# A transformer block with dilated attention, spatial gating and a feed-forward layer

A Trainium2 kernel in Tile, and a series of changes to it. Each change is traced through the code, then its result is given.

The kernel computes one block for 256 tokens: attention and a spatially gated branch, a gated merge, a layer norm, a squared-ReLU feed-forward layer and a second layer norm. Weights arrive as chunks in three `raw` buffers, and `emit_splits` divides each into pieces whose float32r `hi` and `lo` parts go into `w2` tiles under tags taken from the list `free`. A Python list of steps runs the weight matmuls piece by piece into the six PSUM banks of `ps`, the work between steps uses the two of `psx`, and `run_step` returns a piece's tag to `free` when its last use has been issued. Attention, spatial gating and most of the norm work are hung on chosen steps through `at`, and results are evacuated by the Scalar and Vector engines, with one square root chain on `nc.gpsimd` at the end. `manual_schedule` keeps the written order, semaphores follow from the tile accesses, and a tile whose tag has one slot waits for the release of the tag's previous tile.

## The inputs

The reference program's inputs, by name, type and shape:

~~~text
x: float32 [1, 256, 2048]
w_in: float32 [1, 2048, 9216]
rel_bias: float32 [32, 8]
ln_v_gain: float32 [1, 1024]
ln_v_bias: float32 [1, 1024]
w_spatial: float32 [1, 8, 128, 128]
b_spatial: float32 [1, 8, 128]
w_proj_a: float32 [1, 1024, 2048]
w_proj_b: float32 [1, 1024, 2048]
w_out: float32 [1, 2048, 2048]
ln1_gain: float32 [1, 2048]
ln1_bias: float32 [1, 2048]
w_ff1: float32 [1, 2048, 8192]
b_ff1: float32 [1, 8192]
w_ff2: float32 [1, 8192, 2048]
b_ff2: float32 [1, 2048]
ln2_gain: float32 [1, 2048]
ln2_bias: float32 [1, 2048]
~~~

## The kernel

This version passes the check below.

~~~python
import math
from contextlib import ExitStack
import numpy as np
import concourse.bass as bass
import concourse.tile as tile
from concourse import mybir
from concourse.masks import make_identity
from concourse._compat import with_exitstack
F32 = mybir.dt.float32
F32R = mybir.dt.float32r
I32 = mybir.dt.int32
AF = mybir.ActivationFunctionType
ALU = mybir.AluOpType
AX = mybir.AxisListType
P = 128
S = 256
NT = S // P
D = 2048
H = 8
DH = 128
DA = H * DH
G = 8
DB = G * 128
FF = 4 * D
CW = 512
KC = 4
KH = 2
NRAW = 3
RING = tuple(f"R{i}" for i in range(6))
LOOK = len(RING) - 1
NCT = CW // P
WARM = 6
NBUCKET = 32
MAXDIST = 2048
ALPHA = 2.0 ** 0.25
EPS = 1e-5
NEG = -1e30
SCALE = DH ** -0.5
PATTERNS = ((128, 1), (512, 4), (2048, 16))
MAGIC = 0x5F3759DF
def shape_constants():
    m = np.arange(384)
    n = 255 - m
    nf = np.maximum(n, 1).astype(np.float32)
    ex = NBUCKET // 2
    large = ex + (np.log(nf / np.float32(ex)) / np.float32(math.log(MAXDIST / ex))
                  * np.float32(NBUCKET - ex)).astype(np.int32)
    bucket = np.where(n < ex, np.maximum(n, 0), np.minimum(large, NBUCKET - 1))
    def count(k):
        return sum(((k >= 0) & (k % d == 0) & (k <= w)).astype(np.float32) for w, d in PATTERNS)
    oh = np.zeros((P, 384), np.float32)
    oh[bucket, m] = 1.0
    oh[NBUCKET] = np.where(count(n) > 0, 0.0, NEG)
    mult = count(128 + np.arange(P)[:, None] - np.arange(256)[None, :])
    return oh, mult.astype(np.float32)
@with_exitstack
def block_kernel(ctx: ExitStack, tc: tile.TileContext, xT, x, w_in, rel_bias, lnv_g, lnv_b, wsT, b_sp,
                 w_pa, w_pb, w_out, ln1_g, ln1_b, ln1_gT, ln1_bT, w_ff1, b_ff1, w_ff2, b_ff2, ln2_g, ln2_b,
                 c_oh, c_mult, out):
    nc = tc.nc
    big = ctx.enter_context(tc.tile_pool(name="big", bufs=1))
    raws = ctx.enter_context(tc.tile_pool(name="raws", bufs=NRAW))
    work = ctx.enter_context(tc.tile_pool(name="work", bufs=2))
    small = ctx.enter_context(tc.tile_pool(name="small", bufs=2))
    dram = ctx.enter_context(tc.tile_pool(name="dram", bufs=1, space=bass.MemoryType.DRAM))
    ps = ctx.enter_context(tc.tile_pool(name="ps", bufs=6, space=bass.MemoryType.PSUM))
    psx = ctx.enter_context(tc.tile_pool(name="psx", bufs=2, space=bass.MemoryType.PSUM))
    ctx.enter_context(tc.manual_schedule())
    def f32(ap):
        return ap.bitcast(F32)
    def bcast(src, n, off=0):
        return bass.AP(tensor=src.tensor, offset=src.offset + off, ap=[[0, P], [1, n]])
    def hilo(hi, lo, src):
        nc.scalar.activation(hi, src, AF.Copy)
        nc.vector.tensor_tensor(lo, src, f32(hi), op=ALU.subtract)
    chunks, pieces, steps = [], [], []
    raw_t, load_with, split_with, load_post = {}, {}, {}, {}
    free = []
    state = dict(split=0)
    class Group:
        def __init__(self, src, col, nk, act, mode, evac, row=0, tags=(), sub=None, after=None):
            self.src, self.col, self.nk, self.act, self.mode, self.evac = src, col, nk, act, mode, evac
            self.row, self.tags, self.sub, self.after = row, tags, sub or nc.vector, after
            self.p = {}
    def add_pieces(g, sizes=None, cs=None):
        out = []
        for c in cs or range(g.nk // KC):
            r0 = g.row + c * KC * P
            chunks.append(g.src[r0:r0 + KC * P, g.col:g.col + CW].rearrange("(k p) n -> p k n", p=P))
            k0 = 0
            for n in (sizes or {}).get(c, (KH,) * (KC // KH)):
                out.append(len(pieces))
                pieces.append(dict(g=g, chunk=len(chunks) - 1, k0=k0, k=c * KC + k0, n=n, last=k0 + n == KC, uses=0))
                k0 += n
        return out
    def add_step(piece, part, first=False, last=False):
        pieces[piece]["uses"] += 1
        steps.append((piece, part, first, last))
        return len(steps) - 1
    def add_group(g, sizes=None):
        hs = add_pieces(g, sizes)
        for h in hs:
            add_step(h, "all", h == hs[0], h == hs[-1])
    def issue_load(j):
        if j >= len(chunks):
            return
        raw_t[j] = raws.tile([P, KC, CW], F32, name="raw")
        parts = [(h["k0"], h["n"]) for h in pieces if h["chunk"] == j] if j < 4 else [(0, KC)]
        for k0, n in parts:
            nc.sync.dma_start(raw_t[j][:, k0:k0 + n, :], chunks[j][:, k0:k0 + n, :])
            if j in load_with:
                load_with[j](k0, n)
    def emit_splits():
        while state["split"] < len(pieces):
            h = pieces[state["split"]]
            tags = h["g"].tags
            tag = next((t for t in free if t in tags), None) or next((t for t in free if t in RING), None)
            if tag is None:
                return
            free.remove(tag)
            if h["chunk"] in split_with:
                split_with[h["chunk"]](h["k0"], h["n"])
            n = h["n"]
            t = big.tile([P, 2, KH, CW], F32R, name="w2", tag=tag)
            h["tag"], h["hi"], h["lo"] = tag, t[:, 0, :n, :], t[:, 1, :n, :]
            sl = raw_t[h["chunk"]][:, h["k0"]:h["k0"] + n, :]
            if h["g"].sub is nc.gpsimd:
                nc.vector.tensor_copy(h["hi"], sl)
            else:
                nc.scalar.activation(h["hi"], sl, AF.Copy)
            h["g"].sub.tensor_tensor(h["lo"], sl, f32(h["hi"]), op=ALU.subtract)
            state["split"] += 1
            if h["last"]:
                issue_load(h["chunk"] + NRAW)
                for f in load_post.pop(h["chunk"], []):
                    f()
    def bank(g, i):
        if i not in g.p:
            g.p[i] = ps.tile([P, CW], F32, name="mm")
        return g.p[i]
    def run_step(s):
        piece, part, first, last = steps[s]
        h = pieces[piece]
        g, n, k0 = h["g"], h["n"], h["k"]
        hi, lo = h["hi"], h["lo"]
        if g.mode == "as":
            toks = range(NT) if part == "all" else [part]
            if n == 1:
                ps_ = [bank(g, i) for i in toks]
                av = g.act(k0)
                a = [[av[:, e * S + i * P:e * S + (i + 1) * P] for e in range(2)] for i in toks]
                for i in toks:
                    nc.tensor.matmul(ps_[i], a[i][0], hi[:, 0], start=first, stop=False)
                    nc.tensor.matmul(ps_[i], a[i][1], hi[:, 0], start=False, stop=False)
                for i in toks:
                    nc.tensor.matmul(ps_[i], a[i][0], lo[:, 0], start=False, stop=False)
            for i in toks if n > 1 else ():
                t, cs = (i[0], slice(i[1] * S, (i[1] + 1) * S)) if isinstance(i, tuple) else (i, slice(0, CW))
                p = bank(g, i)[:, cs]
                for kk in range(n):
                    av = g.act(k0 + kk)
                    ah, al = av[:, t * P:(t + 1) * P], av[:, S + t * P:S + (t + 1) * P]
                    nc.tensor.matmul(p, ah, hi[:, kk, cs], start=first and kk == 0, stop=False)
                    nc.tensor.matmul(p, ah, lo[:, kk, cs], start=False, stop=False)
                    nc.tensor.matmul(p, al, hi[:, kk, cs], start=False, stop=last and kk == n - 1)
        else:
            toks = {"lo01": (0, 1), "lo23": (2, 3)}.get(part, range(NCT))
            for ot in toks:
                p = bank(g, ot)
                ws_ = slice(ot * P, (ot + 1) * P)
                for kk in range(n):
                    av = g.act(k0 + kk)
                    st, en = first and kk == 0, last and kk == n - 1
                    if part == "all":
                        nc.tensor.matmul(p, hi[:, kk, ws_], av, start=st, stop=False)
                    if part in ("all", "lo01", "lo23"):
                        nc.tensor.matmul(p[:, :S], lo[:, kk, ws_], av[:, :S], start=False, stop=en)
                    if part in (0, 1):
                        ts = slice(part * P, (part + 1) * P)
                        nc.tensor.matmul(p.rearrange("p (a t) -> p a t", a=2)[:, :, ts], hi[:, kk, ws_],
                                         av.rearrange("p (a t) -> p a t", a=2)[:, :, ts], start=st, stop=False)
        h["uses"] -= 1
        if h["uses"] == 0:
            free.append(h["tag"])
        if last:
            for i in toks:
                g.evac(i, g.p.pop(i))
            if g.after and not g.p:
                g.after()
    later, rounds = [], []
    def halves(p, bias=None):
        t = work.tile([P, S], F32, name="half", tag="half", bufs=3)
        if bias is None:
            nc.scalar.activation(t, p[:, S:], AF.Copy)
        else:
            nc.scalar.activation(t, p[:, S:], AF.Identity, bias=bias)
        s = work.tile([P, S], F32, name="sum", tag="sum", bufs=7)
        nc.vector.tensor_tensor(s, p[:, :S], t, op=ALU.add)
        return s
    def quads(name, tags):
        return [big.tile([P, 4, 2 * S], F32R, name=f"{name}{i}", tag=t) for i, t in enumerate(tags)]
    xs = quads("xs", [f"S1{i}" for i in range(4)])
    qT = big.tile([P, H, S], F32, name="qT", tag="A0")
    kT = big.tile([P, H, S], F32, name="kT", tag="A1")
    vN = big.tile([P, NT, DA], F32, name="vN", tag="A2")
    Bt = big.tile([P, H, S], F32, name="Bt", tag="A3")
    attnT = quads("attnT", ["A4", "A5"])
    vb = big.tile([P, NT, DB], F32, name="vb", tag="S5")
    lnv = big.tile([P, 2, DB], F32, name="lnv", tag="S6")
    wb = big.tile([P, 2, G, P], F32, name="wb", tag="W")
    ws, bsp = wb[:, 0], wb[:, 1]
    mult = big.tile([P, S], F32, name="mult")
    ident = big.tile([P, P], F32, name="ident")
    bff1 = big.tile([P, FF // P], F32, name="bff1")
    gb1 = big.tile([P, 2, D // P], F32, name="gb1")
    tiles = {}
    def bias_rows():
        rb = work.tile([P, P], F32, name="rb", tag="pt")
        oh = work.tile([P, 384], F32, name="oh", tag="e")
        nc.gpsimd.memset(rb, 0.0)
        nc.gpsimd.memset(rb[NBUCKET:NBUCKET + 1, :H], 1.0)
        nc.sync.dma_start(rb[:NBUCKET, :H], rel_bias)
        nc.sync.dma_start(oh, c_oh)
        tiles["rb"], tiles["oh"] = rb, oh
    def bias_toeplitz():
        pr = psx.tile([P, CW], F32, name="aux")
        nc.tensor.matmul(pr[:, :384], tiles["rb"], tiles["oh"], start=True, stop=True)
        rows = work.tile([H, 384], F32, name="rows", tag="s")
        nc.scalar.activation(rows, pr[:H, :384], AF.Copy)
        scr = dram.tile([H, P, 384], F32, name="scr")
        nc.gpsimd.dma_start(scr, rows[:, None, :].to_broadcast([H, P, 384]))
        base = scr[:, :, :]
        nc.gpsimd.dma_start(Bt, bass.AP(tensor=base.tensor, offset=base.offset + P - 1,
                                        ap=[[383, P], [P * 384, H], [1, S]]))
    att = {}
    def attn_scores(h):
        p = psx.tile([P, CW], F32, name="aux")
        nc.tensor.matmul(p[:, :P], qT[:, h, :P], kT[:, h, :P], start=True, stop=True)
        nc.tensor.matmul(p[:, P:P + S], qT[:, h, P:], kT[:, h, :], start=True, stop=True)
        s = work.tile([P, P + S], F32, name="s", tag="s")
        ng = small.tile([P, NT], F32, name="ng")
        den = small.tile([P, NT], F32, name="den")
        for t, (sl, bt) in enumerate(((slice(0, P), Bt[:, h, P:]), (slice(P, P + S), Bt[:, h, :]))):
            nc.vector.scalar_tensor_tensor(s[:, sl], p[:, sl], SCALE, bt, op0=ALU.mult, op1=ALU.add)
            nc.vector.tensor_reduce(ng[:, t:t + 1], s[:, sl], axis=AX.X, op=ALU.max, negate=True)
        e = work.tile([P, P + S], F32, name="e", tag="e")
        for t, (sl, mu) in enumerate(((slice(0, P), mult[:, P:]), (slice(P, P + S), mult))):
            nc.scalar.activation(e[:, sl], s[:, sl], AF.Exp, bias=ng[:, t:t + 1])
            nc.vector.scalar_tensor_tensor(s[:, sl], e[:, sl], 1.0, mu, op0=ALU.mult, op1=ALU.mult,
                                           accum_out=den[:, t:t + 1])
        rec = small.tile([P, NT], F32, name="rec")
        nc.vector.reciprocal(rec, den)
        for t, sl in enumerate((slice(0, P), slice(P, P + S))):
            nc.vector.tensor_scalar(e[:, sl], s[:, sl], rec[:, t:t + 1], None, op0=ALU.mult)
        att[h] = e
    def attn_transpose(h):
        e = att[h]
        p = psx.tile([P, CW], F32, name="aux")
        for c in range(3):
            nc.tensor.transpose(p[:, c * P:(c + 1) * P], e[:, c * P:(c + 1) * P], ident)
        pt = work.tile([P, P + S], F32, name="pt", tag="pt")
        nc.scalar.activation(pt, p[:, :P + S], AF.Copy)
        att[h] = pt
    def attn_values(h):
        pt = att.pop(h)
        p = psx.tile([P, CW], F32, name="aux")
        nc.tensor.matmul(p[:, :S], vN[:, 0, h * DH:(h + 1) * DH], pt[:, :S], start=True, stop=False)
        nc.tensor.matmul(p[:, P:S], vN[:, 1, h * DH:(h + 1) * DH], pt[:, S:], start=False, stop=True)
        d = attnT[h // 4][:, h % 4, :]
        hilo(d[:, :S], d[:, S:], p[:, :S])
    def rsqrt(var, n, eng=None):
        eng = eng or nc.vector
        v = small.tile([P, n], F32, name="rv")
        hv = small.tile([P, n], F32, name="rh")
        y = small.tile([P, n], F32, name="ry")
        t = small.tile([P, n], F32, name="rt")
        eng.tensor_scalar(v, var, EPS, None, op0=ALU.add)
        eng.tensor_scalar(hv, var, EPS, -0.5, op0=ALU.add, op1=ALU.mult)
        eng.tensor_scalar(y.bitcast(I32), v.bitcast(I32), -0.5, float(MAGIC), op0=ALU.mult, op1=ALU.add)
        for _ in range(3):
            if n == 1:
                eng.tensor_scalar(t, y, hv, y, op0=ALU.mult, op1=ALU.mult)
                eng.tensor_scalar(y, t, 1.5, y, op0=ALU.add, op1=ALU.mult)
            else:
                eng.tensor_tensor(t, y, y, op=ALU.mult)
                eng.tensor_tensor(t, t, hv, op=ALU.mult)
                eng.scalar_tensor_tensor(y, t, 1.5, y, op0=ALU.add, op1=ALU.mult)
        return y
    def ln_stats(t):
        mv = small.tile([P, 2], F32, name="mv", bufs=4)
        nc.vector.bn_aggr(mv, tiles["st"][:, t, :, :].rearrange("p a b -> p (a b)"))
        tiles["mv", t], tiles["r", t] = mv, rsqrt(mv[:, 1:2], 1)
    def ln_v_stats():
        st = tiles["vst"]
        mv = small.tile([P, NT, 2], F32, name="mvv")
        for t in range(NT):
            nc.vector.bn_aggr(mv[:, t, :], st[:, t, :, :].rearrange("p a b -> p (a b)"))
        tiles["vmv"], tiles["vr"] = mv, rsqrt(mv[:, :, 1], NT)
    def ln_v(t, c):
        mv, r = tiles["vmv"], tiles["vr"]
        sl = slice(c * CW, (c + 1) * CW)
        nc.vector.scalar_tensor_tensor(vb[:, t, sl], vb[:, t, sl], mv[:, t, 0:1], lnv[:, 0, sl],
                                       op0=ALU.subtract, op1=ALU.mult)
        nc.vector.scalar_tensor_tensor(vb[:, t, sl], vb[:, t, sl], r[:, t:t + 1], lnv[:, 1, sl],
                                       op0=ALU.mult, op1=ALU.add)
    def gmlp(g):
        uT = tiles["uT"]
        if g == 0:
            tiles["gmlpT"] = quads("gmlpT", ["S40", "S41"])
        p = psx.tile([P, CW], F32, name="aux")
        for c in range(NT):
            nc.tensor.matmul(p[:, c * P:(c + 1) * P], vb[:, c, g * P:(g + 1) * P], ws[:, g, :],
                             start=True, stop=True)
        z = work.tile([P, NT, P], F32, name="z", tag="half", bufs=3)
        nc.vector.tensor_tensor(z, p[:, :S].rearrange("p (c i) -> p c i", c=NT),
                                bsp[:, g:g + 1, :].to_broadcast([P, NT, P]), op=ALU.add)
        zz = work.tile([P, S], F32, name="zz", tag="sum", bufs=7)
        nc.vector.tensor_tensor(zz, z.rearrange("p c i -> p (c i)"), uT[:, g, :], op=ALU.mult)
        d = tiles["gmlpT"][g // 4][:, g % 4, :]
        rounds.append((hilo, d[:, :S], d[:, S:], zz))
    def ev_qk(dst, base):
        def ev(ot, p):
            t = work.tile([P, S], F32, name="half", tag="half", bufs=3)
            nc.scalar.activation(t, p[:, S:], AF.Copy)
            nc.vector.tensor_tensor(dst[:, base + ot, :], p[:, :S], t, op=ALU.add)
        return ev
    def ev_v(base):
        def ev(ot, p):
            nc.scalar.activation(vN[:, ot, base:base + CW], p, AF.Copy)
        return ev
    def ev_vb(c):
        def ev(ot, p):
            if c == 0 and ot == 0:
                tiles["vst"] = small.tile([P, NT, 2, 6], F32, name="vst", bufs=1)
            d = vb[:, ot, c * CW:(c + 1) * CW]
            nc.scalar.activation(d, p, AF.Gelu_apprx_tanh)
            nc.vector.bn_stats(tiles["vst"][:, ot, c, :], d)
        return ev
    def ev_u(base):
        def fin(ot, s):
            if base + ot == 0:
                tiles["uT"] = big.tile([P, G, S], F32, name="uT", tag="S6")
            nc.scalar.activation(tiles["uT"][:, base + ot, :], s, AF.Gelu_apprx_tanh)
        def ev(ot, p):
            later.append((fin, ot, halves(p)))
        return ev
    def ev_gate(w, g):
        def fin(ot, s):
            if w == 0 and ot == 0:
                tiles["G", g] = big.tile([P, 2, NCT, S], F32, name="gate", tag=f"A{g}")
            nc.scalar.activation(tiles["G", g][:, w, ot, :], s, AF.Sigmoid)
        def ev(ot, p):
            later.append((fin, ot, halves(p)))
        return ev
    def ev_ya(g):
        def fin(ot, s):
            gt = tiles["G", g]
            nc.vector.tensor_tensor(gt[:, 0, ot, :], gt[:, 0, ot, :], s, op=ALU.mult)
        def ev(ot, p):
            later.append((fin, ot, halves(p)))
        return ev
    def ev_yb(g):
        def fin(ot, s):
            if g == 0 and ot == 0:
                tiles["merged"] = quads("merged", [f"S1{i}" for i in range(4)])
            gt, d = tiles["G", g], tiles["merged"][g][:, ot, :]
            nc.vector.tensor_tensor(s, s, gt[:, 1, ot, :], op=ALU.mult)
            nc.vector.tensor_tensor(s, s, gt[:, 0, ot, :], op=ALU.add)
            rounds.append((hilo, d[:, :S], d[:, S:], s))
        def ev(ot, p):
            later.append((fin, ot, halves(p)))
        return ev
    def start_residual():
        for t in range(NT):
            tiles["y", t] = big.tile([P, D], F32, name="y", tag=f"S4{t}")
            nc.gpsimd.dma_start(tiles["y", t], x[t * P:(t + 1) * P, :])
        tiles["st"] = small.tile([P, NT, 4, 6], F32, name="st")
    def ev_out(c):
        def ev(t, p):
            y = tiles["y", t][:, c * CW:(c + 1) * CW]
            nc.vector.scalar_tensor_tensor(y, y, ALPHA, p, op0=ALU.mult, op1=ALU.add)
            nc.vector.bn_stats(tiles["st"][:, t, c, :], y)
            if c == 3:
                ln_stats(t)
                normalise(t, 0)
        return ev
    def normalise(t, c):
        z = tiles["y", t][:, c * CW:(c + 1) * CW]
        if c == 0:
            nc.vector.tensor_scalar(z, z, tiles["mv", t][:, 0:1], tiles["r", t], op0=ALU.subtract, op1=ALU.mult)
            neg = tiles["neg", t] = small.tile([P, 1], F32, name="neg")
            nc.vector.scalar_tensor_tensor(neg, tiles["mv", t][:, 0:1], -1.0, tiles["r", t], op0=ALU.mult, op1=ALU.mult)
        else:
            nc.scalar.activation(z, z, AF.Identity, bias=tiles["neg", t], scale=tiles["r", t])
    def ln1_part(t, c):
        if t == 0 and c == 0:
            tiles["hT"] = quads("hT", ["S5", "A4", "A5", "W"])
        p = psx.tile([P, CW], F32, name="aux")
        for kk in range(4):
            k = c * 4 + kk
            nc.tensor.transpose(p[:, kk * P:(kk + 1) * P], tiles["y", t][:, k * P:(k + 1) * P], ident)
        if c < 3:
            normalise(t, c + 1)
        for e in range(2):
            hf = work.tile([P, 2, P], F32, name="hf", tag="se"[e])
            for kk in range(2):
                k = c * 4 + 2 * e + kk
                src, gn, bn = p[:, (2 * e + kk) * P:(2 * e + kk + 1) * P], gb1[:, 0, k:k + 1], gb1[:, 1, k:k + 1]
                if e:
                    nc.vector.tensor_scalar(hf[:, kk, :], src, gn, bn, op0=ALU.mult, op1=ALU.add)
                else:
                    nc.scalar.activation(hf[:, kk, :], src, AF.Identity, bias=bn, scale=gn)
            d = tiles["hT"][c][:, 2 * e:2 * e + 2, :]
            hi, lo = d[:, :, t * P:(t + 1) * P], d[:, :, S + t * P:S + (t + 1) * P]
            if e:
                nc.vector.tensor_copy(hi, hf)
            else:
                nc.scalar.activation(hi, hf, AF.Copy)
            nc.vector.tensor_tensor(lo, hf, f32(hi), op=ALU.subtract)
    def load_wide(key, src, tag):
        tiles[key] = big.tile([P, D], F32, name="wide", tag=tag)
        nc.gpsimd.dma_start(tiles[key], bcast(src, D))
    def residual2(c, part):
        sl = slice(c * CW, (c + 1) * CW)
        bb = tiles["b_ff2"][:, sl]
        if part == 0:
            nc.vector.scalar_tensor_tensor(bb, tiles["ln1_b"][:, sl], ALPHA, bb, op0=ALU.mult, op1=ALU.add)
        else:
            y = tiles["y", part - 1][:, sl]
            nc.vector.scalar_tensor_tensor(y, y, ALPHA, tiles["ln1_g"][:, sl], op0=ALU.mult, op1=ALU.mult)
            nc.vector.tensor_tensor(y, y, bb, op=ALU.add)
    def ev_ff1(f):
        def fin(ot, s):
            if ot == 0:
                tiles["a", f] = big.tile([P, NCT, 2 * S], F32R, name="a", tag=f"A{f % 4}")
            a = tiles["a", f]
            q = work.tile([P, S], F32, name="sq", tag="sum", bufs=7)
            nc.vector.scalar_tensor_tensor(q, s, 0.0, s, op0=ALU.max, op1=ALU.mult)
            rounds.append((hilo, a[:, ot, :S], a[:, ot, S:], q))
        def ev(ot, p):
            k = f * NCT + ot
            later.append((fin, ot, halves(p, bff1[:, k:k + 1])))
        return ev
    NB = FF // 1024
    LATE = ("A4", "A5", "W", "S10", "S11", "S12")
    def ev_ff2(blk, c):
        def ev(i, p):
            t, half = i if isinstance(i, tuple) else (i, None)
            y = tiles["y", t][:, c * CW:(c + 1) * CW]
            if blk == NB - 1 and c == 0:
                tiles["st2", t] = small.tile([P, 8, 6], F32, name="st2")
            if half is None:
                nc.vector.tensor_tensor(y, y, p, op=ALU.add)
            else:
                ys = y[:, half * S:(half + 1) * S]
                nc.vector.tensor_tensor(ys, ys, p[:, half * S:(half + 1) * S], op=ALU.add)
            if blk == NB - 1:
                for e in range(2) if half is None else (half,):
                    nc.vector.bn_stats(tiles["st2", t][:, 2 * c + e, :], y[:, e * S:(e + 1) * S])
                if c == 3 and half in (None, 1):
                    (ln2_last if t == NT - 1 else ln2_stats)(t)
        return ev
    def ln2_stats(t):
        mv = small.tile([P, 2], F32, name="mv", bufs=4)
        nc.vector.bn_aggr(mv, tiles["st2", t].rearrange("p a b -> p (a b)"))
        tiles["mv2", t], tiles["r2", t] = mv, rsqrt(mv[:, 1:2], 1)
    def ln2_scale(t, c):
        sl = slice(c * CW, (c + 1) * CW)
        z = tiles["y", t][:, sl]
        nc.vector.scalar_tensor_tensor(z, z, tiles["mv2", t][:, 0:1], tiles["ln2_g"][:, sl],
                                       op0=ALU.subtract, op1=ALU.mult)
    def ln2_shift(t, c, parts=1):
        w = CW // parts
        for k in range(parts):
            sl = slice(c * CW + k * w, c * CW + (k + 1) * w)
            z = tiles["y", t][:, sl]
            nc.vector.scalar_tensor_tensor(z, z, tiles["r2", t], tiles["ln2_b"][:, sl], op0=ALU.mult, op1=ALU.add)
            nc.sync.dma_start(out[t * P:(t + 1) * P, sl], z)
    def ln2_block(t, c):
        ln2_scale(t, c)
        ln2_shift(t, c)
    def ln2_last(t):
        mv = small.tile([P, 2], F32, name="mv", bufs=4)
        nc.vector.bn_aggr(mv, tiles["st2", t].rearrange("p a b -> p (a b)"))
        tiles["mv2", t] = mv
        r = tiles["r2", t] = rsqrt(mv[:, 1:2], 1, nc.gpsimd)
        pb = {}
        for c in (3, 2):
            pb[c] = psx.tile([P, CW], F32, name="aux")
            nc.tensor.matmul(pb[c], ident, tiles["ln2_b"][:, c * CW:(c + 1) * CW], start=True, stop=False)
        for c in (3, 2, 0):
            ln2_scale(t, c)
        dg = work.tile([P, P], F32, name="dg", tag="half", bufs=3)
        nc.vector.tensor_scalar(dg, ident, r, None, op0=ALU.mult)
        for c in (3, 2):
            sl = slice(c * CW, (c + 1) * CW)
            z = tiles["y", t][:, sl]
            nc.tensor.matmul(pb[c], dg, z, start=False, stop=True)
            nc.scalar.activation(z, pb[c], AF.Copy)
            nc.scalar.dma_start(out[t * P:(t + 1) * P, sl], z)
        ln2_shift(t, 0)
        ln2_scale(t, 1)
        ln2_shift(t, 1, 2)
    def quad(key):
        return lambda k: tiles[key][k // 4][:, k % 4, :]
    tiles["xs"], tiles["attnT"] = xs, attnT
    actx = quad("xs")
    side = {}
    def at(s, f, *a):
        side.setdefault(s, []).append((f, a))
    o_q, o_k, o_v = 0, DA, 2 * DA
    o_u, o_vb, o_ga, o_gb = 3 * DA, 3 * DA + DB, 3 * DA + 2 * DB, 3 * DA + 2 * DB + D
    gs = [Group(w_in, o_v + i * CW, 16, actx, "as", ev_v(i * CW)) for i in range(2)]
    for c in range(4):
        for g in gs:
            hs = add_pieces(g, {0: (1,) * KC} if g is gs[0] else None, (c,))
            for h in hs:
                add_step(h, "all", c == 0 and h == hs[0], c == 3 and h == hs[-1])
    for i in range(2):
        add_group(Group(w_in, o_q + i * CW, 16, actx, "ws", ev_qk(qT, i * NCT)))
    for i in range(2):
        add_group(Group(w_in, o_k + i * CW, 16, actx, "ws", ev_qk(kT, i * NCT)))
    at(len(steps) - 10, bias_toeplitz)
    s_att = len(steps)
    for h in range(H):
        at(s_att + 1 + 2 * h, attn_scores, h)
        at(s_att + 4 + 2 * h, attn_transpose, h)
        at(s_att + 6 + 2 * h, attn_values, h)
    for i in range(2):
        add_group(Group(w_in, o_vb + i * CW, 16, actx, "as", ev_vb(i)))
    at(len(steps), ln_v_stats)
    for i in range(4):
        at(len(steps) + 1 + i, ln_v, i % 2, i // 2)
    for i in range(2):
        add_group(Group(w_in, o_u + i * CW, 16, actx, "ws", ev_u(i * NCT)))
    for g in range(G):
        at(len(steps) + 3 + 2 * g, gmlp, g)
    for i in range(4):
        add_group(Group(w_in, o_ga + i * CW, 16, actx, "ws", ev_gate(0, i)))
    for i in range(4):
        add_group(Group(w_in, o_gb + i * CW, 16, actx, "ws", ev_gate(1, i)))
    for i in range(4):
        add_group(Group(w_pa, i * CW, 8, quad("attnT"), "ws", ev_ya(i)))
        add_group(Group(w_pb, i * CW, 8, quad("gmlpT"), "ws", ev_yb(i), after=start_residual if i == 3 else None))
    for i in range(3):
        add_group(Group(w_out, i * CW, 16, quad("merged"), "as", ev_out(i)))
    spare = ("A0", "A1", "A2", "A3", "S6")
    wide = tuple(f"S1{i}" for i in range(4))
    at(len(steps), free.extend, spare)
    g = Group(w_out, 3 * CW, 16, quad("merged"), "as", ev_out(3), tags=spare)
    hs = add_pieces(g)
    for t in range(NT):
        for h in hs:
            s = add_step(h, t, h == hs[0], h == hs[-1])
        for c in range(4):
            at((s + 4 + c + (c == 3) if t == 0 else s + 5 + c), ln1_part, t, c)
    at(s + 9, free.extend, wide)
    g = Group(w_ff1, 0, 16, quad("hT"), "ws", ev_ff1(0), tags=spare, sub=nc.gpsimd)
    hs = add_pieces(g)
    for part in (0, 1, "lo01", "lo23"):
        for h in hs:
            s = add_step(h, part, part == 0 and h == hs[0], part not in (0, 1) and h == hs[-1])
    at(s + 1, load_wide, "ln2_b", ln2_b, "S6")
    def ff1(f):
        add_group(Group(w_ff1, f * CW, 16, quad("hT"), "ws", ev_ff1(f), tags=wide if f == 1 else ()))
    def ff2(blk, c):
        return Group(w_ff2, c * CW, 8, lambda k: tiles["a", 2 * blk + k // NCT][:, k % NCT, :], "as",
                     ev_ff2(blk, c), row=blk * 1024, tags=LATE if blk == NB - 1 else ())
    ff1(1)
    for key, src, tag in (("b_ff2", b_ff2, "S10"), ("ln1_b", ln1_b, "S11"), ("ln1_g", ln1_g, "S12"),
                          ("ln2_g", ln2_g, "S13")):
        at(len(steps) - 1, load_wide, key, src, tag)
    for i in range(4):
        for j in range(3):
            at(len(steps) + 4 + 3 * i + j, residual2, i, j)
    for b in range(1, NB):
        ff1(2 * b)
        ff1(2 * b + 1)
        if b == NB - 1:
            at(len(steps), free.extend, LATE[:3])
        for c in range(4):
            add_group(ff2(b - 1, c))
    add_group(ff2(NB - 1, 0))
    hss = [add_pieces(ff2(NB - 1, c)) for c in range(1, 4)]
    for part, hs in ((0, hss[0]), (0, hss[1]), (0, hss[2]), (1, hss[0]), (1, hss[1]), ((1, 0), hss[2]), ((1, 1), hss[2])):
        for h in hs:
            s = add_step(h, part, h == hs[0], h == hs[-1])
        if part == 0 and hs is hss[2]:
            for c in range(4):
                at(s + 1 + 2 * c, ln2_block, 0, c)
    xr = xT.rearrange("(k p) s -> p k s", p=P)
    xraw = [big.tile([P, 8, S], F32, name="xraw", tag=f"S4{i}") for i in range(2)]
    def load_x(c):
        def f(k0, n):
            k = (c % 2) * 4 + k0
            eng = nc.scalar if c == 0 else nc.sync
            eng.dma_start(xraw[c // 2][:, k:k + n, :], xr[:, c * 4 + k0:c * 4 + k0 + n, :])
        return f
    def split_x(c):
        def f(k0, n):
            if c == 0:
                ks = [(k0, n)]
            else:
                ks = [(0, KC)] if k0 == 0 else []
            for k, m in ks:
                src = xraw[c // 2][:, (c % 2) * 4 + k:(c % 2) * 4 + k + m, :]
                hi, lo = xs[c][:, k:k + m, :S], xs[c][:, k:k + m, S:]
                nc.vector.tensor_copy(hi, src)
                nc.vector.tensor_tensor(lo, src, f32(hi), op=ALU.subtract)
        return f
    load_with.update({2 * c: load_x(c) for c in range(4)})
    split_with.update({2 * c: split_x(c) for c in range(4)})
    free.extend(RING)
    for j in range(NRAW):
        issue_load(j)
    make_identity(nc, ident)
    warm = psx.tile([P, CW], F32, name="aux")
    for _ in range(WARM):
        nc.tensor.matmul(warm[:, :P], ident, ident, start=True, stop=True)
    wide_loads = [(lnv[:, i, :], bcast(s, DB)) for i, s in enumerate((lnv_g, lnv_b))]
    wide_loads += [(ws, wsT), (bsp.rearrange("p g i -> p (g i)"), bcast(b_sp, DB)), (bff1, b_ff1),
                   (gb1[:, 0, :], ln1_gT), (gb1[:, 1, :], ln1_bT), (mult, c_mult)]
    for i, (d, s) in enumerate(wide_loads):
        load_post[7 + i] = [lambda d=d, s=s: nc.sync.dma_start(d, s)]
    load_post[6] = [bias_rows]
    def mask_spatial():
        nc.gpsimd.affine_select(ws, ws, pattern=[[0, G], [1, P]], compare_op=ALU.is_ge, fill=0.0,
                                base=0, channel_multiplier=-1)
    at(s_att, mask_spatial)
    for s in range(len(steps)):
        for f, a in side.get(s, []):
            if f == free.extend:
                f(*a)
        emit_splits()
        for _ in range(len(rounds)):
            f, *a = rounds.pop(0)
            f(*a)
        for _ in range(1 + (len(later) > 4) if later else 0):
            f, *a = later.pop(0)
            f(*a)
        run_step(s)
        for f, a in side.get(s, []):
            if f != free.extend:
                f(*a)
_OUTS = [((S, D), 'float32')]
def kernel(**inputs):
    import concourse.bacc as _bacc
    from concourse.bass_utils import run_bass_kernel_spmd as _run
    a = {k: np.asarray(v) for k, v in inputs.items()}
    oh, mult = shape_constants()
    c = np.ascontiguousarray
    feeds = [
        ("xT", c(a["x"][0].T)), ("x", c(a["x"][0])), ("w_in", c(a["w_in"][0])), ("rel_bias", c(a["rel_bias"])),
        ("lnv_g", c(a["ln_v_gain"][0])), ("lnv_b", c(a["ln_v_bias"][0])),
        ("wsT", c(a["w_spatial"][0].transpose(2, 0, 1))), ("b_sp", c(a["b_spatial"][0].reshape(-1))),
        ("w_pa", c(a["w_proj_a"][0])), ("w_pb", c(a["w_proj_b"][0])), ("w_out", c(a["w_out"][0])),
        ("ln1_g", c(a["ln1_gain"][0])), ("ln1_b", c(a["ln1_bias"][0])),
        ("ln1_gT", c(a["ln1_gain"][0].reshape(D // P, P).T)), ("ln1_bT", c(a["ln1_bias"][0].reshape(D // P, P).T)),
        ("w_ff1", c(a["w_ff1"][0])), ("b_ff1", c(a["b_ff1"][0].reshape(FF // P, P).T)),
        ("w_ff2", c(a["w_ff2"][0])), ("b_ff2", c(a["b_ff2"][0])),
        ("ln2_g", c(a["ln2_gain"][0])), ("ln2_b", c(a["ln2_bias"][0])),
        ("c_oh", oh), ("c_mult", mult),
    ]
    nc = _bacc.Bacc("TRN2", target_bir_lowering=False, num_devices=1, dynamic_dma_scratch_size=8192)
    arrays, args = {}, []
    for name, v in feeds:
        arrays[f"in_{name}_dram"] = v
        args.append(nc.dram_tensor(f"in_{name}_dram", v.shape, mybir.dt.from_np(v.dtype), kind="ExternalInput").ap())
    args.append(nc.dram_tensor("out_0_dram", (S, D), F32, kind="ExternalOutput").ap())
    with tile.TileContext(nc) as tc:
        block_kernel(tc, *args)
    r = _run(nc, [arrays], core_ids=[0])
    return r.results[0]["out_0_dram"].reshape(1, S, D)
~~~

## The check

Each version is built for the chip and then run in the instruction-level simulator with its race detector on. The run must end, and the outputs must be finite and agree with the reference within bounds. A version can fail by a data race (a PSUM bank conflict among them), a semaphore race, a deadlock, NaN or inf, wrong values, a read of memory that it has not written, or a refusal by the build. The simulator fills memory that was never written with NaN and refuses most reads of bytes that still belong to an earlier tile. Tile gives a tile its slot at its first write; tiles of one tag take their slots in the order in which the code first writes them, while other ready work may be reordered; a deadlock over slots is found when the kernel is built.

## Change 1, to the kernel above

~~~diff
--- before.py
+++ after.py
@@ -279,12 +279,11 @@
         eng.tensor_scalar(y.bitcast(I32), v.bitcast(I32), -0.5, float(MAGIC), op0=ALU.mult, op1=ALU.add)
         for _ in range(3):
             if n == 1:
-                eng.tensor_scalar(t, y, hv, y, op0=ALU.mult, op1=ALU.mult)
-                eng.tensor_scalar(y, t, 1.5, y, op0=ALU.add, op1=ALU.mult)
+                eng.scalar_tensor_tensor(t, y, hv, y, op0=ALU.mult, op1=ALU.mult)
             else:
                 eng.tensor_tensor(t, y, y, op=ALU.mult)
                 eng.tensor_tensor(t, t, hv, op=ALU.mult)
-                eng.scalar_tensor_tensor(y, t, 1.5, y, op0=ALU.add, op1=ALU.mult)
+            eng.scalar_tensor_tensor(y, t, 1.5, y, op0=ALU.add, op1=ALU.mult)
         return y
     def ln_stats(t):
         mv = small.tile([P, 2], F32, name="mv", bufs=4)
@@ -577,7 +576,7 @@
         ff1(2 * b)
         ff1(2 * b + 1)
         if b == NB - 1:
-            at(len(steps), free.extend, LATE[:3])
+            at(len(steps), free.extend, LATE)
         for c in range(4):
             add_group(ff2(b - 1, c))
     add_group(ff2(NB - 1, 0))
~~~

The change has the `n == 1` branch of `rsqrt` use `scalar_tensor_tensor` for both halves of each iteration, sharing the update of `y` with the other branch, and frees all of `LATE` instead of `LATE[:3]`. Two things are to be checked: whether `nc.gpsimd`, passed by `ln2_last`, can execute `scalar_tensor_tensor` as written, and whether each tag stands in `free` at most once after the `free.extend`.

`ln2_last` calls `rsqrt(mv[:, 1:2], 1, nc.gpsimd)`, so there `n` is 1 and `eng` is the Pool engine. Both lines of the changed loop are now `eng.scalar_tensor_tensor`: one writes `t`, the shared one writes `y`. `ln_stats`, `ln2_stats` and `ln_v_stats` pass no engine and get `nc.vector`. `scalar_tensor_tensor` is an instruction of the Vector engine alone. In `ln2_last` the three `tensor_scalar` lines ahead of the loop are accepted, and the line that writes `t` on the first trip is refused as it is issued.

`wide` entered `S10` to `S13` in `free` before `ff1(1)`, and `run_step` appended each again after its last use there. No later group lists them until the last block, so all of `LATE` gives `S10`, `S11` and `S12` a second entry, and two live pieces can share a one-slot tag. That second fault concerns slots, which are allotted when the `TileContext` exits. The refusal comes sooner, while `block_kernel` is still issuing instructions.

Verdict: the build refuses it.

Result: the version was refused by the build.

~~~text
ValueError: I-10679: Engine Pool is invalid for TensorScalarPtr instruction. Must be DVE. A scalar_tensor_tensor runs only on the Vector engine (DVE), and the compiler refuses the program. Use nc.vector.scalar_tensor_tensor
  line 187, in run_step: g.evac(i, g.p.pop(i))
  line 460, in ev: (ln2_last if t == NT - 1 else ln2_stats)(t)
  line 485, in ln2_last: r = tiles["r2", t] = rsqrt(mv[:, 1:2], 1, nc.gpsimd)
  line 282, in rsqrt: eng.scalar_tensor_tensor(t, y, hv, y, op0=ALU.mult, op1=ALU.mult)
~~~

## Change 2, to the kernel above

~~~diff
--- before.py
+++ after.py
@@ -284,7 +284,7 @@
             else:
                 eng.tensor_tensor(t, y, y, op=ALU.mult)
                 eng.tensor_tensor(t, t, hv, op=ALU.mult)
-                eng.scalar_tensor_tensor(y, t, 1.5, y, op0=ALU.add, op1=ALU.mult)
+            eng.scalar_tensor_tensor(y, t, 1.5, y, op0=ALU.add, op1=ALU.mult)
         return y
     def ln_stats(t):
         mv = small.tile([P, 2], F32, name="mv", bufs=4)
@@ -577,7 +577,7 @@
         ff1(2 * b)
         ff1(2 * b + 1)
         if b == NB - 1:
-            at(len(steps), free.extend, LATE[:3])
+            at(len(steps), free.extend, LATE)
         for c in range(4):
             add_group(ff2(b - 1, c))
     add_group(ff2(NB - 1, 0))
~~~

The change moves the `scalar_tensor_tensor` that updates `y` in `rsqrt` out of the `else` branch so that it runs for every `n`, and frees all of `LATE` instead of `LATE[:3]`. Two things are to be checked: whether each iteration with `n == 1` applies the Newton factor to `y` exactly once, and whether each tag stands in `free` at most once after the `free.extend`.

The `n == 1` branch keeps `eng.tensor_scalar(y, t, 1.5, y, op0=ALU.add, op1=ALU.mult)`. The outdented `eng.scalar_tensor_tensor(y, t, 1.5, y, op0=ALU.add, op1=ALU.mult)` then multiplies `y` by the same `t + 1.5` again, since `t` is not recomputed. An estimate off by a small relative error e leaves such a trip off by about -e, so three trips do not refine it. That is a fault of values, visible only in a run.

The same line also decides the build. `ln2_last` calls `rsqrt` with `n` = 1 and `nc.gpsimd`. Formerly that path met only `tensor_scalar`; now, after two of them in the first trip, it issues `scalar_tensor_tensor` on the Pool engine. That instruction exists only on the Vector engine, so the program is refused there.

`S10`, `S11` and `S12` already stand in `free` since `ff1(1)` returned them, so all of `LATE` doubles them. Slots are allotted when the `TileContext` exits, after the refused instruction.

Verdict: the build refuses it.

Result: the version was refused by the build.

~~~text
ValueError: I-10690: Engine Pool is invalid for TensorScalarPtr instruction. Must be DVE. A scalar_tensor_tensor runs only on the Vector engine (DVE), and the compiler refuses the program. Use nc.vector.scalar_tensor_tensor
  line 187, in run_step: g.evac(i, g.p.pop(i))
  line 461, in ev: (ln2_last if t == NT - 1 else ln2_stats)(t)
  line 486, in ln2_last: r = tiles["r2", t] = rsqrt(mv[:, 1:2], 1, nc.gpsimd)
  line 287, in rsqrt: eng.scalar_tensor_tensor(y, t, 1.5, y, op0=ALU.add, op1=ALU.mult)
~~~

## Change 3, to the kernel above

~~~diff
--- before.py
+++ after.py
@@ -577,7 +577,7 @@
         ff1(2 * b)
         ff1(2 * b + 1)
         if b == NB - 1:
-            at(len(steps), free.extend, LATE[:3])
+            at(len(steps), free.extend, LATE)
         for c in range(4):
             add_group(ff2(b - 1, c))
     add_group(ff2(NB - 1, 0))
~~~

The change passes all six tags of `LATE`, rather than the first three, to the `free.extend` scheduled before the last block's predecessor `ff2` groups. Two things are to be checked: whether `S10`, `S11` and `S12` are absent from `free` when that call adds them, and whether every `residual2` read of `b_ff2`, `ln1_b` and `ln1_g` precedes the first `w2` piece written under those tags.

`wide` enters `free` before `ff1(1)`, whose pieces return `S10` to `S13` in that order; nothing takes them from `free` until the last block. Let L be the first step of `ff2(6, 0)`. The call at L leaves nine entries that carry tags of `LATE`: `S10`, `S11`, `S12`, `A4`, `A5`, `W`, `S10`, `S11`, `S12`. Thus `S10`, `S11` and `S12` are doubled.

`residual2` ends 16 steps after the last step of `ff1(1)`, 193 before L, so its reads come first.

Number the last block's pieces 0 to 15. At L+10 the ring's six tags are held, and pieces 0 to 8 take the nine entries: 0 and 6 both get `S10`. Piece 6 only waits for step L+16. Ring tags then serve pieces 9 to 14. Step L+16 returns piece 0's `S10`, and piece 15 receives it at L+17.

Piece 6 is `hss[0][2]`, read at L+22 and, with part 1, at L+34. Piece 15 is `hss[2][3]`, read at L+31. Its activation waits for piece 6's release after L+34. `manual_schedule` keeps the matmuls in the written order, so L+34 waits behind L+31, which needs piece 15. The circle is closed.

Verdict: it deadlocks.

Result: the version deadlocked.

~~~text
DeadlockException: Deadlock detected!
Tile w2_10402 (needed by I-10403, InstActivation from kernel.py::130) is waiting for a slot of tag 'S10' of pool 'big' (bufs=1); all of that tag's slots are held by w2_10279.
If the tiles on a line above must be live at the same time, raise bufs= for their tag or give some of them another tag.
  line 670, in kernel: with tile.TileContext(nc) as tc:
~~~

## Change 4, to the kernel above

~~~diff
--- before.py
+++ after.py
@@ -593,8 +593,7 @@
     def load_x(c):
         def f(k0, n):
             k = (c % 2) * 4 + k0
-            eng = nc.scalar if c == 0 else nc.sync
-            eng.dma_start(xraw[c // 2][:, k:k + n, :], xr[:, c * 4 + k0:c * 4 + k0 + n, :])
+            nc.sync.dma_start(xraw[c // 2][:, k:k + n, :], xr[:, c * 4 + k0:c * 4 + k0 + n, :])
         return f
     def split_x(c):
         def f(k0, n):
@@ -614,9 +613,6 @@
     for j in range(NRAW):
         issue_load(j)
     make_identity(nc, ident)
-    warm = psx.tile([P, CW], F32, name="aux")
-    for _ in range(WARM):
-        nc.tensor.matmul(warm[:, :P], ident, ident, start=True, stop=True)
     wide_loads = [(lnv[:, i, :], bcast(s, DB)) for i, s in enumerate((lnv_g, lnv_b))]
     wide_loads += [(ws, wsT), (bsp.rearrange("p g i -> p (g i)"), bcast(b_sp, DB)), (bff1, b_ff1),
                    (gb1[:, 0, :], ln1_gT), (gb1[:, 1, :], ln1_bT), (mult, c_mult)]
~~~

The change issues every `load_x` transfer from `nc.sync`, including those of the first chunk, and removes the `warm` tile with its matmuls on `ident`. Two things are to be checked: whether every `xraw` load on the `nc.sync` queue can complete before the `split_x` that reads it without a circular wait, and whether every later `aux` tile of `psx` is independent of what `warm` left there.

`xraw` is the first tenant of `S40` and `S41`, so its loads wait for no earlier tile. Chunks 0 to 2 are issued at the start into three empty `raw` slots, and with them `load_x` fills entries 0 to 3 of `xraw[0]` in four transfers and 4 to 7 in two. `split_x` for those entries is written later and depends on these transfers. Chunk 4, with the next `x` part, reuses the slot of chunk 1, and chunk 6 that of chunk 3. The splits that release these slots read only chunks and `xraw` parts issued earlier on `nc.sync`, and the `w2` tiles they write wait at most for matmuls on earlier pieces. Every wait on that queue therefore points backwards, and no circle arises.

Nothing reads `warm`. Each later `aux` tile begins with a `start=True` matmul or transposes, and its readers stay within written columns: 384 in `bias_toeplitz`, `attn_scores` and `attn_transpose`, 256 in `attn_values` and `gmlp`, 512 in `ln1_part` and `ln2_last`. The `start=False` matmuls in `attn_values` and `ln2_last` add to columns that their own tile's `start=True` matmul wrote. None depends on what `warm` left.

Verdict: it passes the check.

Result: the version passed the check.

## Change 5, to the kernel above

~~~diff
--- before.py
+++ after.py
@@ -105,7 +105,7 @@
         if j >= len(chunks):
             return
         raw_t[j] = raws.tile([P, KC, CW], F32, name="raw")
-        parts = [(h["k0"], h["n"]) for h in pieces if h["chunk"] == j] if j < 4 else [(0, KC)]
+        parts = [(h["k0"], h["n"]) for h in pieces if h["chunk"] == j] if j == 0 else [(0, KC)]
         for k0, n in parts:
             nc.sync.dma_start(raw_t[j][:, k0:k0 + n, :], chunks[j][:, k0:k0 + n, :])
             if j in load_with:
@@ -145,16 +145,7 @@
         hi, lo = h["hi"], h["lo"]
         if g.mode == "as":
             toks = range(NT) if part == "all" else [part]
-            if n == 1:
-                ps_ = [bank(g, i) for i in toks]
-                av = g.act(k0)
-                a = [[av[:, e * S + i * P:e * S + (i + 1) * P] for e in range(2)] for i in toks]
-                for i in toks:
-                    nc.tensor.matmul(ps_[i], a[i][0], hi[:, 0], start=first, stop=False)
-                    nc.tensor.matmul(ps_[i], a[i][1], hi[:, 0], start=False, stop=False)
-                for i in toks:
-                    nc.tensor.matmul(ps_[i], a[i][0], lo[:, 0], start=False, stop=False)
-            for i in toks if n > 1 else ():
+            for i in toks:
                 t, cs = (i[0], slice(i[1] * S, (i[1] + 1) * S)) if isinstance(i, tuple) else (i, slice(0, CW))
                 p = bank(g, i)[:, cs]
                 for kk in range(n):
~~~

The change loads chunks 1 to 3 with one transfer each and removes the separate `n == 1` path of `run_step`, so single-row pieces take the general loop. Two things are to be checked: whether `load_x`, called once for chunk 2, fills all of `xraw` that `split_x` reads for it, and whether the general loop gives single-row pieces the same three products with a correct `start`.

Chunk 2 carries `load_x(1)`, now called once with `k0` = 0 and `n` = 4. Then `k` is 4, and the transfer writes `xraw[0][:, 4:8, :]` from rows 4 to 7 of `xr`. `split_x(1)` acts only on the piece with `k0 == 0`, with `ks = [(0, KC)]`, and reads exactly entries 4 to 7. Chunks 1 and 3 have no `load_with` entry; their single transfer fills all four rows of `raw`, which the two pieces of two rows read. Chunk 0 keeps four one-row transfers, matching its four pieces and the four calls of `split_x(0)`.

Only those four pieces have `n` = 1. In the general loop `kk` takes the value 0, and the three matmuls are `ah` with `hi`, `ah` with `lo` and `al` with `hi`: the same products in another order. `start=first and kk == 0` is true only for the first of these pieces, at its first matmul for each block of 128 tokens. Each block has its own `bank(g, i)` of 512 fp32 columns, one whole PSUM bank, so one block's `start` clears nothing of the other. `last` is false here, and the accumulation continues through later chunks.

Verdict: it passes the check.

Result: the version passed the check.
